# A change to a kernel

A Trainium2 kernel in raw Bass for eight cores. Each change is traced through the code before it is run; then its result is given, and at the end why.

## The inputs

From the reference program:

~~~python
D_MODEL = 1024
BATCH = 1
SEQ = 512
DEPTH = 1
N_META = 16
N_HEADS = 16
N_KV_HEADS = 4
HEAD_DIM = 64
Q_GROUP = N_HEADS // N_KV_HEADS
WINDOW = 128
BLOCK = 128
SSM_WIDTH = D_MODEL // 2
SSM_GROUP_CH = 16
SSM_GROUPS = SSM_WIDTH // SSM_GROUP_CH
SSM_STATE = 64
N_DIR = 2
DT_MIN = 1e-3
DT_MAX = 1e-1
D_FF = 2816
EPS = 1e-6
NEG = -1e30
ATTN_Q = N_HEADS * HEAD_DIM
ATTN_KV = N_KV_HEADS * HEAD_DIM
SPLITS = [ATTN_Q, ATTN_Q + ATTN_KV, ATTN_Q + 2 * ATTN_KV,
          ATTN_Q + 2 * ATTN_KV + SSM_WIDTH,
          ATTN_Q + 2 * ATTN_KV + SSM_WIDTH + D_MODEL]
IN_COLS = ATTN_Q + 2 * ATTN_KV + SSM_WIDTH + 2 * D_MODEL
kernel_name = "hybrid_s5_swa_macaron_encoder"
~~~

The reference program's inputs, by name, type and shape, before any split over the cores:

~~~text
x: float32 [1, 512, 1024]
meta_tokens: float32 [16, 1024]
ffn1_norm: float32 [1, 1024]
ffn1_w_gate: float32 [1, 1024, 2816]
ffn1_w_up: float32 [1, 1024, 2816]
ffn1_w_down: float32 [1, 2816, 1024]
mix_norm: float32 [1, 1024]
w_in: float32 [1, 1024, 4096]
ssm_lam_re: float32 [1, 2, 32, 64]
ssm_lam_im: float32 [1, 2, 32, 64]
ssm_log_dt: float32 [1, 2, 32]
ssm_b_re: float32 [1, 2, 32, 64, 16]
ssm_b_im: float32 [1, 2, 32, 64, 16]
ssm_c_re: float32 [1, 2, 32, 16, 64]
ssm_c_im: float32 [1, 2, 32, 16, 64]
ssm_d: float32 [1, 512]
ssm_w_glu: float32 [1, 512, 512]
attn_sink: float32 [1, 16]
w_branch_ssm: float32 [1, 512, 1024]
w_branch_attn: float32 [1, 1024, 1024]
w_out: float32 [1, 1024, 1024]
ffn2_norm: float32 [1, 1024]
ffn2_w_gate: float32 [1, 1024, 2816]
ffn2_w_up: float32 [1, 1024, 2816]
ffn2_w_down: float32 [1, 2816, 1024]
final_norm: float32 [1024]
~~~

## The kernel

This version passes the check below. Parts that the changes do not touch are left out, as marked.

~~~python
import math
from contextlib import ExitStack
import numpy as np
import concourse.bass as bass
from concourse import mybir
F32 = mybir.dt.float32
F32R = mybir.dt.float32r
ALU = mybir.AluOpType
ACT = mybir.ActivationFunctionType
AX = mybir.AxisListType
CORES = 8
P = 128
D = 1024
KD = D // P
SEQ, META = 512, 16
T = META + SEQ
OWN = SEQ // CORES
PAIR = 2 * OWN
FULL = T // P
REST = T - FULL * P
FF = 2816
KF = FF // P
FH = KF // 2
HALF = T // 2
EPS = 1e-6
# ... lines 26 to 31 stand in the diff
KS = SSM // P
GB = P // CH
CHUNK = 8
NCH = T // CHUNK
OCH = OWN // CHUNK
PCH = 72
COL_Q, COL_K, COL_V = 0, HEADS * DH, (HEADS + KVH) * DH
COL_U = (HEADS + 2 * KVH) * DH
# ... lines 40 to 47 left out
TILES = HEADS // 2
# ... lines 49 to 57 left out
C_K = C_U + 2
C_V = C_K + 1
# ... lines 60 to 71 left out
ACC_BANK = [2, 3, 3, 3, 3, 3, 3, 1, 2, 3, 0, 1, 2] + [j % 2 for j in range(UP2)] + [2, 3]
# ... lines 73 to 91 left out
    slot, before, last = [], [], {}
# ... lines 93 to 97 left out
        before.append(last.get(n, OPENED[n] if n in (S_HI, S_HI + 1, S_X) else None))
# ... lines 99 to 107 left out
class Chain:
    def __init__(self, eng, sem):
        self.eng, self.sem, self.n = eng, sem, 0
    def __call__(self, ins):
        self.n += 1
        ins.then_inc(self.sem, 1)
        self.eng.wait_ge(self.sem, self.n)
def after(eng, sem, n):
    if n > 0:
        eng.wait_ge(sem, n)
def build(nc, tokens, key_distance, ssm_mask, ffn1_norm, ffn1_w_gate, ffn1_w_up, ffn1_w_down, mix_norm, w_in,
# ... lines 119 to 121 left out
    with ExitStack() as ctx:
        def sb(name, shape, dt=F32, stack=ctx):
            return stack.enter_context(nc.sbuf_tensor(name, shape, dt))
        def sem(name):
            return ctx.enter_context(nc.semaphore(name))
        with ExitStack() as s0:
            xh = sb("xh", [P, KD, T], F32R, s0)
            xl = sb("xl", [P, KD, T], F32R, s0)
        x_area = sb("x_area", [P, 2 * KD * T - CW])
        x_slot = sb("x_slot", [P, CW])
        at = 0
        def over_x(*shape):
            nonlocal at
            n = int(np.prod(shape))
            part = x_area[:, at:at + n]
            at += n
            dims = "abcd"[:len(shape)]
            return part.rearrange(f"p ({' '.join(dims)}) -> p {' '.join(dims)}", **dict(zip(dims, shape)))
# ... lines 140 to 155 stand in the diff
        with ExitStack() as s0:
            wh = sb("wh", [P, 2, CW], F32R, s0)
        wh_slot = sb("wh_slot", [P, 2, CW])
        ident = sb("ident", [P, P])
        fold = sb("fold", [P, OWN])
        ones = sb("ones", [P, P])
        gains = sb("gains", [P, 4, KD])
# ... lines 163 to 169 stand in the diff
        negslope = sb("negslope", [P, TILES])
        negsink = sb("negsink", [P, TILES])
        prm = sb("prm", [P, PRM_ROWS, GROUPS])
        mask = sb("mask", [P, NCH])
        h_own = sb("h_own", [P, KD, OWN])
        sums = sb("sums", [P, 2 * GB * PCH])
# ... lines 176 to 181 stand in the diff
        PS = ctx.enter_context(nc.psum_tensor("PS", [P, 8, 512], F32))
        with ExitStack() as s1:
            hT = sb("hT", [P, KD, T], stack=s1)
            gh = sb("gh", [P, FH, T], F32R, s1)
            gl = sb("gl", [P, FH, T], F32R, s1)
            t1 = sb("t1", [P, 2, T], stack=s1)
            t2 = sb("t2", [P, 2, T], stack=s1)
# ... lines 189 to 193 left out
            cpw = sb("cpw", [P, 2, GROUPS, CHUNK], stack=s1)
# ... lines 195 to 203 left out
        dt_raw = kern_row[0:GROUPS, 3 * P:3 * P + 2]
        power_tmp = [kern_row[:, (4 + q) * P:(5 + q) * P] for q in (0, 1)]
        with ExitStack() as s2:
            scan_tmp = sb("scan_tmp", [P, 4, GB, NCH], stack=s2)
            ta, tb = scan_tmp[:, 0:2], scan_tmp[:, 2:4]
            uT = scan_tmp[:].rearrange("p q g k -> p (q g k)").rearrange("p (b s k) -> p b s k", b=KS, s=CHUNK)
            U = sb("U", [P, GROUPS, NCH], stack=s2)
            w1b = sb("w1b", [P, 2, 2, GB, P], stack=s2)
            cpb = sb("cpb", [P, 2, 2, GB, P], stack=s2)
            toep = sb("toep", [P, 2, GB, P], stack=s2)
            eb = sb("eb", [P, 2, 2, GB, PCH], stack=s2)
            decay = sb("decay", [P, 2, GB, NCH], stack=s2)
            sin_ = sb("sin_", [P, 2, 2, GB, NCH], stack=s2)
# ... lines 217 to 228 stand in the diff
            arg = sb("arg", [P, KS * OWN], stack=s2)
            z = sb("z", [P, KS * OWN], stack=s2)
            sig = sb("sig", [P, KS, OWN], stack=s2)
            ysf = sb("ysf", [P, KS, OWN], stack=s2)
            mg = sb("mg", [P, 2, 2, KD // 2, OWN], stack=s2)
            sqo = sb("sqo", [P, KD, OWN], stack=s2)
            yas = sb("yas", [P, KD, OWN], stack=s2)
            f1 = sb("f1", [P, 2, 2, OWN], stack=s2)
            ssq_o = sb("ssq_o", [P, OWN], stack=s2)
            var_o = sb("var_o", [P, 1], stack=s2)
            rstd_o = sb("rstd_o", [P, 1], stack=s2)
            sb("to_w1b", [P, 2 * GROUPS * NCH - 3664], stack=s2)
            more = sb("more", [P, MORE + 1, CW], stack=s2)
# ... lines 242 to 248 stand in the diff
        phase_dram = nc.dram_tensor("phase_kept", [KS, P, 2 * GB * PCH], F32, kind="Internal").ap()
        toep_dram = nc.dram_tensor("toep_kept", [KS, CHUNK, CH, GB, P], F32, kind="Internal").ap()
        u_dram = nc.dram_tensor("u_regroup", [KS, GB, CH, CHUNK, NCH], F32, kind="Internal").ap()
        x_loaded = [sem("x_loaded0"), sem("x_loaded1")]
        gain_loaded, const_loaded, lam_loaded = (sem(n) for n in ("gain_loaded", "const_loaded", "lam_loaded"))
        consts_made, lam_dt, lam_tr = sem("consts_made"), sem("lam_dt"), sem("lam_tr")
        act_small, act_small_done, powers_ready = sem("act_small"), sem("act_small_done"), sem("powers_ready")
        dve_chain, pool_chain = sem("dve_chain"), sem("pool_chain")
        w_loaded = [sem(f"w_loaded{slot}") for slot in range(N_SLOTS)]
        w_hi, w_lo, chunk_done = sem("w_hi"), sem("w_lo"), sem("chunk_done")
        half_loaded = sem("half_loaded")
        x_tr, x_copied = sem("x_tr"), sem("x_copied")
        norms = [{k: sem(f"{k}_{n}") for k in ("sq_ready", "xh_ready", "sum_ready", "xl_ready", "ssq_mm", "var_ready",
                                               "rcol_ready", "diag_ready", "bcast_mm", "rstd_ready")} for n in (0, 1)]
        gate_mm, gate_scaled, silu_done, up_scaled, gg_ready, gh_ready, gl_ready, down_added = (sem(n) for n in (
            "gate_mm", "gate_scaled", "silu_done", "up_scaled", "gg_ready", "gh_ready", "gl_ready", "down_added"))
        (ssm_in, ct_mm, ct_ev, bb_ready, w1t_ready, w1t_mm, w1_ev, phase_ready, kernels_ready, lag_mm, lag_ev,
         krow_mm, krow_ev, lag0_ready, w1_kept, cp_kept, phase_kept, toep_kept) = (sem(n) for n in (
            "ssm_in", "ct_mm", "ct_ev", "bb_ready", "w1t_ready", "w1t_mm", "w1_ev", "phase_ready", "kernels_ready",
            "lag_mm", "lag_ev", "krow_mm", "krow_ev", "lag0_ready", "w1_kept", "cp_kept", "phase_kept", "toep_kept"))
        u_mm, u_ready, k_mm, k_ready, v_ready = (sem(n) for n in ("u_mm", "u_ready", "k_mm", "k_ready", "v_ready"))
        u_out, u_in = ([sem(f"{n}{i}") for i in (0, 1)] for n in ("u_out", "u_in"))
        xo_ready, q_ready = sem("xo_ready"), sem("q_ready")
        w1_in, cp_in, toep_in, phase_in = ([sem(f"{n}{par}") for par in (0, 1)] for n in (
            "w1_in", "cp_in", "toep_in", "phase_in"))
        decay_ready = sem("decay_ready")
        (sin_mm, sin_ev, sx_ready, u_own_ready, y_mm, y_rows, y_turned, y_ev, gelu_arg, gelu_exp, z_ready, picks_made
         ) = (sem(n) for n in (
# ... lines 277 to 284 stand in the diff
               for n in (2, 3)]
        silu2, gg2 = sem("silu2"), sem("gg2")
        down2_half, bcast_o_mm, stored = sem("down2_half"), sem("bcast_o_mm"), sem("stored")
        block = ctx.enter_context(nc.Block())
        F, B = slice(0, STATE), slice(STATE, P)
        def tile(t):
            return slice(t * P, min((t + 1) * P, T))
        def x_bank(k):
            return k + 1 if k < KD - 1 else 2
        def pair_of(bank):
            return PS[:, bank:bank + 2, 0:HALF]
        def in_halves(row):
            return row.rearrange("p (a n) -> p a n", a=2)
        def ssm_banks(c):
            part = c % (FH + KD)
            if part >= FH:
                return [2, 3, 6, 7]
            first = 4 * (1 - (c // (FH + KD) * FH + part) % 2)
# ... lines 303 to 310 stand in the diff
            for s in (w1_kept, cp_kept, phase_kept):
                eng.wait_ge(s, 16 * KS)
            eng.wait_ge(toep_kept, 16 * CHUNK * KS)
# ... lines 314 to 323 left out
            return more[:, n - S_MORE] if n < S_KEYS else keys_slot[:]
        def hi(c):
            return wh[:, c % 2]
# ... lines 327 to 333 stand in the diff
        def _(sp):
            def weight_chunk(c, parts, first_half=None):
                if BEFORE[c] is not None:
                    sp.wait_ge(chunk_done, BEFORE[c] + 1)
                elif S_ADDED <= SLOT[c] < S_HI:
                    all_kept(sp)
                elif S_MORE <= SLOT[c] < S_SCAN:
                    sp.wait_ge(sin_mm, 2 * KS)
                elif S_SCAN <= SLOT[c] < S_KEYS:
                    sp.wait_ge(y_mm, KS)
                elif SLOT[c] == S_KEYS:
                    sp.wait_ge(pv_mm, TILES)
                if first_half is not None:
                    sp.dma_start(*first_half).then_inc(half_loaded, 16)
                for dst, src in parts:
# ... lines 349 to 355 stand in the diff
            for half in (0, 1):
                cols = slice(half * D // 2, (half + 1) * D // 2)
                sp.dma_start(x_nat[0:REST, FULL, cols], tokens[FULL * P:T, cols]).then_inc(x_loaded[half], 16)
                sp.dma_start(x_nat[:, 0:FULL, cols], tokens[0:FULL * P, cols].rearrange("(t p) n -> p t n", p=P)
# ... lines 360 to 410 left out
            for h, part in enumerate(HALVES):
                sp.wait_ge(own[1]["xn_ready"], h + 1)
                sp.dma_start(out.rearrange("k p n -> p k n")[:, part], xn[:, part]).then_inc(stored, 16)
            sp.wait_ge(stored, 32)
        @block.gpsimd
        def _(pool):
# ... lines 417 to 433 left out
            def powers(tab, re, im):
# ... lines 435 to 438 left out
                for w in (1, 2, 4):
                    o = [prm[:, q + w + 1:q + 2 * w + 1] for q in (tab, tab + 9)]
                    lo = [prm[:, q + 1:q + w + 1] for q in (tab, tab + 9)]
# ... lines 442 to 451 left out
            pool.memset(ones[:], 1.0)
# ... lines 453 to 458 left out
            for t in range(TILES):
                for b in (0, 1):
                    slope = float(np.float32(2.0 ** (-8.0 * (2 * t + b + 1) / HEADS)))
                    step(pool.memset(negslope[b * OWN:(b + 1) * OWN, t:t + 1], -slope))
            pool.wait_ge(lam_loaded, 48)
            pool.tensor_copy(lam_raw[:, 2], dt_raw.unsqueeze(2).to_broadcast([GROUPS, 2, STATE])
# ... lines 465 to 471 stand in the diff
                    for dr in (0, 1):
                        pool.dma_start(c_raw[:, ri, dr * STATE:(dr + 1) * STATE],
                                       c_par[0, dr].rearrange("g c p -> (g c) p")[i * P:(i + 1) * P, :]
                                       ).then_inc(ssm_in, 16)
                for ri, b_par in enumerate((ssm_b_re, ssm_b_im)):
# ... lines 477 to 480 left out
            for k in range(KD):
                pool.wait_ge(norms[0]["sq_ready"], k + 1)
                pool.wait_ge(norms[0]["sum_ready"], k + 1)
                pool.tensor_tensor(ssum, ssum, t1[:, k % 2], ALU.add).then_inc(norms[0]["sum_ready"], 1)
# ... lines 485 to 570 left out
            def output_kernels_in(i):
                after(pool, y_mm, i - 1)
# ... lines 573 to 575 left out
            pool.wait_ge(chunk_done, C_U)
# ... lines 577 to 579 left out
            input_kernel_in(0)
            phases_in(0)
            for s in u_in:
# ... lines 583 to 593 stand in the diff
            phases_in(3)
            spread_decay(3)
            output_kernels_in(2)
            output_kernels_in(3)
            for s in own:
                pool.wait_ge(s["var_ready"], 1)
                pool.tensor_tensor(rstd_o[:], var_o[:], expo[:], ALU.pow).then_inc(s["rstd_ready"], 1)
        @block.tensor
        def _(pe):
# ... lines 603 to 610 left out
            def stand(bank, c, t0, nk, x_hi, x_lo, ready=None, from_k=0, beside=None):
                for k in range(nk):
                    if ready is not None:
                        pe.wait_ge(ready, from_k + k + 1)
                    cols = slice((t0 + k) * P, (t0 + k + 1) * P)
# ... lines 616 to 637 left out
            def sum_squares(n):
                s = norms[n]
                pe.wait_ge(s["sum_ready"], KD + 1)
                for t in range(FULL + 1):
                    cols = tile(t)
# ... lines 643 to 699 left out
            def up_chunk(f):
# ... lines 701 to 741 left out
                stand(4 * b + 2, c, KD, KD, xh, xl, beside=beside).then_inc(chunk_done, 1)
            def down_chunk(half, m):
# ... lines 744 to 758 left out
                stand(down_bank(half, m), c, 0, FH, gh, gl, gl_ready if m == 0 else None, half * FH, beside
                      ).then_inc(chunk_done, 1)
# ... lines 761 to 780 left out
            for j in (0, 1):
                c = C_U + j
                chunk_ready(c)
                for t in (0, 1):
# ... lines 785 to 788 left out
                    stand(2 * bt, c, t * KD, KD, xh, xl, norms[1]["xl_ready"] if bt == 0 else None
                          ).then_inc(chunk_done if t else u_mm, 1)
# ... lines 791 to 795 left out
            chunk_ready(C_K)
            for a in (0, 1):
                pe.wait_ge(u_ready, a + 1)
# ... lines 799 to 809 stand in the diff
                if n == 1:
                    pe.wait_ge(q_ready, 1)
                turn(B_Q + n)
            def own_chunk(n, k):
                c = C_Q + 2 * n + k
                chunk_ready(c)
                if k == 0:
# ... lines 817 to 820 left out
                    after(pe, gates_ev, n - 2)
                stream(ACC_BANK[B_Q + n], c, lambda j: xo[:, 4 * k + j, :], 4, k == 0, k == 1).then_inc(chunk_done, 1)
# ... lines 823 to 848 left out
            def turn_y(n):
                pe.wait_ge(y_rows, n + 1)
                for t in range(CHUNK):
                    for h in (0, 1):
                        o = PS[h * OWN:(h + 1) * OWN, 5, n * P:(n + 1) * P].rearrange("p (r t k) -> p r t k", r=2, t=CHUNK)
                        ins = pe.matmul(o[:, :, t, :], y_row[:, n, t * 4 * CH:(t + 1) * 4 * CH], row_pick[:, h::2, :],
                                        start=True, stop=True)
                ins.then_inc(y_turned, 1)
            def scores(t):
                a, b, rp = t // 4, t // 2 % 2, t % 2
# ... lines 859 to 895 stand in the diff
            own_chunk(1, 0)
            turn_own(0)
            own_chunk(1, 1)
# ... lines 899 to 910 left out
            own_chunk(4, 0)
            own_chunk(4, 1)
            ssm_output(1)
# ... lines 914 to 925 stand in the diff
                    turn_y(1)
                if t < 2:
                    own_chunk(5, t)
                if t == 2:
                    turn_own(5)
                if t == TILES - 2:
# ... lines 932 to 934 left out
                    stream(ACC_BANK[B_GLU], C_GLU, lambda j: z[:, j * OWN:(j + 1) * OWN], KS, True, True
                           ).then_inc(chunk_done, 1)
# ... lines 937 to 939 left out
            pe.wait_ge(yas_ready, 1)
            pe.wait_ge(biased, TILES)
            for n in (0, 1):
                b = B_BA + n
                for a in (0, 1):
                    c = C_BA + 2 * n + a
                    chunk_ready(c)
                    stream(ACC_BANK[b], c, lambda j: yas[:, a * QG + j, :], QG, a == 0, a == 1).then_inc(chunk_done, 1)
# ... lines 948 to 950 left out
            for n in (0, 1):
                b = B_BS + n
                chunk_ready(C_BS + n)
                stream(ACC_BANK[b], C_BS + n, lambda j: ysf[:, j, :], KS, True, True).then_inc(chunk_done, 1)
# ... lines 955 to 957 left out
            for k in (0, 1):
                pe.wait_ge(mg_ready, k + 1)
                for n in (0, 1):
                    c = C_OUT + 2 * k + n
                    chunk_ready(c)
                    stream(ACC_BANK[B_OUT + n], c, lambda j: mg[:, k, 0, j, :], 4, k == 0, k == 1,
                           B_OUT if k == 1 and n == 1 else None).then_inc(chunk_done, 1)
# ... lines 965 to 972 left out
            for j in range(UP2):
                b = B_UP2 + j
                for k in (0, 1):
# ... lines 976 to 981 left out
                    stream(ACC_BANK[b], c, lambda i: xn[:, 4 * k + i, :], 4, k == 0, k == 1).then_inc(chunk_done, 1)
# ... lines 983 to 991 left out
            for j in range(KF // 2 - 1):
# ... lines 993 to 997 left out
                ins.then_inc(chunk_done, 1)
# ... lines 999 to 1008 left out
            down_part(last, 1, 1).then_inc(chunk_done, 1)
# ... lines 1010 to 1020 left out
        def _(act):
            def tn(k):
                return prm[:, k]
            def split_hi(c):
                after(act, chunk_done, c - 1)
                act.wait_ge(w_loaded[SLOT[c]], LOAD * FILLS[c])
                act.activation(hi(c)[:, 0:words(c)], raw(c)[:, 0:words(c)], ACT.Copy).then_inc(w_hi, 1)
            def evacuate(b):
                if b == B_DOWN2:
                    act.wait_ge(down2_half, 1)
                else:
                    act.wait_ge(chunk_done, BLOCK_END[b] + 1)
                after(act, tr_mm, b - 1)
                dst, src = ev[:, b % 2], PS[:, ACC_BANK[b], :]
                if b < B_GATE:
                    dst = dst.rearrange("p (r b d) -> p r b d", b=2, r=QG)
                    src = src.rearrange("p (b r d) -> p r b d", b=2, r=QG)
                act.activation(dst, src, ACT.Copy).then_inc(ev_ready, 1)
# ... lines 1039 to 1046 left out
            def rstd_out(n):
                act.wait_ge(norms[n]["bcast_mm"], 1)
                act.activation(rstd_b[:, 0:FULL * P], PS[:, 6, :], ACT.Copy)
                act.activation(rstd_b[:, FULL * P:T], PS[:, 7, 0:REST], ACT.Copy).then_inc(norms[n]["rstd_ready"], 1)
            def ssm_kernels(c, stages):
                banks = ssm_banks(c)
                for i, stage in ssm_slots(c):
# ... lines 1054 to 1060 left out
                    if stage == 4:
                        act.wait_ge(w1t_mm, i + 1)
                        after(act, toep_kept, 16 * CHUNK * i)
                        for ri in (0, 1):
                            act.activation(w1[:, ri].rearrange("p (a g) n -> p a (g n)", a=2),
                                           PS[:, banks[2 * ri]:banks[2 * ri] + 2, :], ACT.Copy).then_inc(w1_ev, 1)
                    if stage == 6:
# ... lines 1068 to 1072 left out
                        act.activation(lag0, PS[:, banks[1], 0:P], ACT.Copy).then_inc(lag_ev, 1)
# ... lines 1074 to 1089 left out
            def up_step(f):
# ... lines 1091 to 1093 left out
                if f == 0:
                    act.wait_ge(lam_tr, 1)
                    act.activation(prm[:, LR:LI + 1].rearrange("p q g -> p (q g)"), PS[:, 5, 0:2 * GROUPS], ACT.Copy)
                    act.activation(tn(DT), PS[:, 5, 2 * GROUPS:3 * GROUPS], ACT.Exp).then_inc(act_small_done, 1)
# ... lines 1098 to 1105 left out
                if f == FH:
                    act.wait_ge(chunk_done, c_down(0, KD - 1) + 1)
                act.activation(gh[:, f % FH, :], t2[:, b], ACT.Copy).then_inc(gh_ready, 1)
# ... lines 1109 to 1123 left out
            for k in range(KD):
# ... lines 1125 to 1127 left out
                if k == 3:
                    act.wait_ge(half_loaded, 16)
                    act.activation(hi(0)[:, 0:KD * P], raw(0)[:, 0:KD * P], ACT.Copy).then_inc(w_hi, 1)
                if k == 6:
                    act.wait_ge(w_loaded[SLOT[0]], LOAD)
                    act.activation(hi(0)[:, KD * P:CW], raw(0)[:, KD * P:CW], ACT.Copy).then_inc(w_hi, 1)
# ... lines 1134 to 1167 left out
            def state_inputs(i):
                after(act, sx_ready, i - 1)
                for ri, bank in ((0, 6), (1, 0)):
                    act.wait_ge(sin_mm, 2 * i + ri + 1)
                    def src(part):
                        return PS[part, bank:bank + 2, 0:4 * NCH].rearrange("p a (g k) -> p a g k", g=4)
                    def dst(part, cols):
                        return sin_[part, i % 2, ri, :, cols].rearrange("p (a g) k -> p a g k", a=2)
                    act.activation(dst(F, slice(0, NCH - OCH)), src(F)[:, :, :, OCH:NCH], ACT.Copy).then_inc(sin_ev, 1)
                    act.activation(dst(F, slice(NCH - OCH, NCH)), src(F)[:, :, :, 0:OCH], ACT.Copy).then_inc(sin_ev, 1)
                    act.activation(dst(B, slice(None, None, -1)), src(B), ACT.Copy).then_inc(sin_ev, 1)
            def queries(a):
                act.wait_ge(tr_mm, a + 1)
                act.activation(qT[:, a].rearrange("p r n -> p (r n)"), PS[:, 4, TR_COL[a]:TR_COL[a] + QG * OWN], ACT.Copy,
                               scale=DH ** -0.5).then_inc(q_ready, 1)
            def gates_out(n):
                act.wait_ge(tr_mm, B_GATE + n + 1)
                act.activation(gsig[:, 4 * n:4 * (n + 1), :].rearrange("p m n -> p (m n)"),
                               PS[:, TR_BANK[B_GATE + n], 0:4 * OWN], ACT.Copy).then_inc(gates_ev, 1)
            def y_out(n):
                act.wait_ge(y_mm, 2 * n + 2)
                act.wait_ge(picks_made, 1)
                for g in range(4):
                    ins = act.activation(y_row[:, n, :].rearrange("p (t g c) -> p g t c", t=CHUNK, g=4)[:, g],
                                         PS[:, Y_BANK[n], g * P:(g + 1) * P].rearrange("p (t c) -> p t c", t=CHUNK),
                                         ACT.Copy, scale=group_pick[:, g:g + 1])
                ins.then_inc(y_rows, 1)
            def exps(t):
                act.wait_ge(negm_ready, t + 1)
                row = sc[:, t % 3, :]
# ... lines 1198 to 1208 stand in the diff
            queries(0)
            evacuate(B_Q + 1)
            state_inputs(0)
# ... lines 1212 to 1225 left out
            act.activation(y1[:], PS[:, 5, 0:KS * OWN], ACT.Copy).then_inc(y_ev, 1)
            act.activation(arg[:], PS[:, 5, 0:KS * OWN], ACT.Square).then_inc(y_ev, 1)
            for t in range(TILES):
                if t + 1 < TILES:
                    exps(t + 1)
                if t == 2:
                    evacuate(B_GATE + 3)
                if t == 3:
# ... lines 1234 to 1240 stand in the diff
                if t == TILES - 1:
                    evacuate(B_GLU)
            act.wait_ge(pv_mm, TILES)
            act.activation(yas[:], PS[:, 4, :].rearrange("p (m n) -> p m n", m=KD), ACT.Copy).then_inc(yas_ready, 1)
# ... lines 1245 to 1249 left out
            for j in range(UP2):
                act.wait_ge(tr_mm, B_UP2 + j + 1)
                after(act, gg2, j - 1)
# ... lines 1253 to 1257 left out
        def _(ve):
            link = Chain(ve, dve_chain)
# ... lines 1260 to 1278 left out
            def norm_step(n, k):
# ... lines 1280 to 1282 left out
                if n == 1:
                    ve.wait_ge(s["sum_ready"], k + 1)
                    ve.tensor_tensor(ssum, ssum, sq, ALU.add).then_inc(s["sum_ready"], 1)
# ... lines 1286 to 1289 left out
            def token_var(n):
# ... lines 1291 to 1293 left out
                ve.tensor_scalar(var[0:REST, FULL:FULL + 1], PS[0:REST, 4, FULL:FULL + 1], 1.0 / D, EPS,
                                 ALU.mult, ALU.add).then_inc(s["var_ready"], 1)
# ... lines 1296 to 1390 left out
            def up_step(f):
# ... lines 1392 to 1406 left out
                ve.wait_ge(chunk_done, c + 1)
# ... lines 1408 to 1416 left out
            def down_step(half, m):
# ... lines 1418 to 1420 left out
                ve.wait_ge(chunk_done, c + 1)
# ... lines 1422 to 1429 left out
            for k in range(KD):
# ... lines 1431 to 1435 left out
                ve.tensor_copy(hT[:, k, 0:FULL * P], PS[:, x_bank(k), :]).then_inc(x_copied, 1)
# ... lines 1437 to 1466 left out
            def u_tile(bt):
                for h in (0, 1):
                    ins = ve.tensor_tensor(
                        uT[:, bt, :, h * (NCH // 2):(h + 1) * (NCH // 2)].rearrange("p s k -> p k s"),
                        PS[:, 2 * bt + h, 0:HALF].rearrange("p (k s) -> p k s", s=CHUNK),
                        rstd_b[:, h * HALF:(h + 1) * HALF].rearrange("p (k s) -> p k s", s=CHUNK), ALU.mult)
                ins.then_inc(u_ready, 1)
            ve.wait_ge(u_mm, 1)
            u_tile(0)
# ... lines 1476 to 1481 stand in the diff
            u_tile(3)
            split_lo(C_V)
            tt(xo[:], h_own[:], rstd_b[:, 0:OWN].unsqueeze(1).to_broadcast([P, KD, OWN]), ALU.mult)
            ve.tensor_tensor(xo[:], xo[:], gains[:, 1, :].unsqueeze(2).to_broadcast([P, KD, OWN]), ALU.mult
                             ).then_inc(xo_ready, 1)
            for a in (0, 1):
                if a:
                    ve.wait_ge(chunk_done, C_K + 1)
                else:
                    ve.wait_ge(k_mm, 1)
                ve.tensor_tensor(in_halves(kT[:, a]), pair_of(2 * a), in_halves(rstd_b[:]), ALU.mult
                                 ).then_inc(k_ready, 1)
            def scan(i):
# ... lines 1495 to 1508 left out
                link(ins)
                after(ve, y_mm, i - 1)
                for part, src in ((F, slice(0, OCH)), (B, slice(None, None, -1))):
                    ve.tensor_tensor(sx[part, par, 0], tu[part, 0, 0, :, src], tu[part, 0, 1, :, src], ALU.subtract)
                    ins = ve.scalar_tensor_tensor(out=sx[part, par, 1], in0=tu[part, 1, 0, :, src], scalar=-1.0,
                                                  in1=tu[part, 1, 1, :, src], op0=ALU.mult, op1=ALU.subtract)
                ins.then_inc(sx_ready, 1)
            for i in range(KS):
                scan(i)
                if i == 0:
                    ve.wait_ge(chunk_done, C_V + 1)
                    picks = ident[:].rearrange("p (q g k) -> p q g k", q=4, g=4)
# ... lines 1521 to 1533 stand in the diff
                                             in1=negsink[:, t:t + 1], op0=ALU.mult, op1=ALU.min))
                ve.tensor_tensor(sk[:, t:t + 1], negm[:, t:t + 1], negsink[:, t:t + 1], ALU.subtract
                                 ).then_inc(negm_ready, 1)
            def normalised(t):
                ve.wait_ge(exp_done, t + 1)
                tt(den[:, t:t + 1], rs[:, t:t + 1], sk[:, t:t + 1], ALU.add)
                link(ve.reciprocal(den[:, t:t + 1], den[:, t:t + 1]))
                ve.tensor_scalar(sc[:, t % 3], sc[:, t % 3], den[:, t:t + 1], None, ALU.mult).then_inc(p_ready, 1)
# ... lines 1542 to 1545 left out
            for t in range(TILES):
                normalised(t)
                if t + 2 < TILES:
                    maxima(t + 2)
                if t == 1:
                    ve.wait_ge(y_ev, 2)
                    link(ve.scalar_tensor_tensor(out=arg[:], in0=arg[:], scalar=1.0 / GELU_CUBIC, in1=y1[:], op0=ALU.add,
                                                 op1=ALU.mult))
                    ve.tensor_scalar(arg[:], arg[:], -EXP_RANGE / GELU_SCALE, None, ALU.max).then_inc(gelu_arg, 1)
                if t == 2:
                    ve.wait_ge(gelu_exp, 1)
# ... lines 1557 to 1565 stand in the diff
            for h in (0, 1):
                ve.wait_ge(tr_mm, B_BS + h + 1)
                ve.wait_ge(gates_sig, 1)
                link(ve.tensor_tensor(mg[:, h], gsig.rearrange("p (b m) n -> p b m n", b=2)[:, :, HALVES[h], :],
                                      PS[:, 6 + h, :].rearrange("p (b m n) -> p b m n", b=2, m=KD // 2), ALU.mult))
                ve.tensor_tensor(mg[:, h, 0], mg[:, h, 0], mg[:, h, 1], ALU.add).then_inc(mg_ready, 1)
            def own_gained(n, part):
                return ve.tensor_tensor(xn[:, part], h_own[:, part],
                                        gains[:, n + 2, part].unsqueeze(2).to_broadcast([P, part.stop - part.start, OWN]),
# ... lines 1575 to 1579 left out
            for h, part in enumerate(HALVES):
# ... lines 1581 to 1583 left out
                own_gained(0, part).then_inc(own[0]["xn_ready"], 1)
            link(ve.tensor_tensor(sqo[:], h_own[:], h_own[:], ALU.mult))
            ve.tensor_reduce(ssq_o[:], sqo[:].rearrange("p k n -> p n k"), AX.X, ALU.add).then_inc(own[0]["sq_ready"], 1)
# ... lines 1587 to 1592 left out
            def evacuate(j):
                b = B_UP2 + j
                ve.wait_ge(chunk_done, BLOCK_END[b] + 1)
# ... lines 1596 to 1603 left out
            for h, part in enumerate(HALVES):
# ... lines 1605 to 1608 left out
                ve.tensor_tensor(sqo[:, part], h_own[:, part], h_own[:, part], ALU.mult).then_inc(own[1]["sq_ready"], 1)
# ... lines 1610 to 1640 left out
    for core in range(CORES):
# ... lines 1642 to 1653 left out
~~~

## The check

Each version is built for the chip and then run in the instruction-level simulator with its race detector on. The run must end, and the outputs must be finite and agree with the reference within bounds. A version can fail by a data race, a semaphore race, a deadlock, NaN or inf, wrong values, a read of memory that it has not written, or a refusal by the build. The simulator fills memory that was never written with NaN and refuses most reads of bytes that still belong to an earlier tile.

## Change 1, to the kernel above

~~~diff
--- before.py
+++ after.py
@@ -26,6 +26,10 @@
 HALVES = [slice(0, KD // 2), slice(KD // 2, KD)]
 HEADS, KVH, DH, QG = 16, 4, 64, 4
 WINDOW = 128
+AHEAD = OWN + WINDOW
+BLOCKS = (T - WINDOW - AHEAD) // OWN + 1
+KEYS = AHEAD + BLOCKS * META + WINDOW
+KTILES = KEYS // P
 FAR = 3e32
 GROUPS, STATE, CH = 32, 64, 16
 SSM = GROUPS * CH
@@ -140,16 +144,15 @@
         ev = over_x(2, 512)
         qT = over_x(2, QG, OWN)
         gsig = over_x(2 * KD, OWN)
-        dist = over_x(T)
-        xn = dist[:, 0:KD * OWN].rearrange("p (k n) -> p k n", k=KD)
-        sc = over_x(3, T)
-        pt = over_x(2, FULL, P)
-        ptr_area = over_x(2, P)
-        ptr = ptr_area[0:REST]
-        y_row = pt.rearrange("p t j n -> p t (j n)")
+        dist_area = over_x(T)
+        dist = dist_area[:, 0:KEYS]
+        xn = dist_area[:, 0:KD * OWN].rearrange("p (k n) -> p k n", k=KD)
+        sc = over_x(3, KEYS)
+        y_row = over_x(2, 4 * P)
+        pt = y_row[:, :, 0:KEYS].rearrange("p t (j n) -> p t j n", n=P)
+        u_own = over_x(GROUPS, OCH)
         row_pick = over_x(4, OCH)
         group_pick = over_x(4)
-        u_own = ptr_area.rearrange("p t n -> p (t n)").rearrange("p (g k) -> p g k", g=GROUPS)
         with ExitStack() as s0:
             ring = sb("ring", [P, SLOTS, CW], stack=s0)
         ring_lo = sb("ring_lo", [P, SLOTS, CW], F32R)
@@ -163,7 +166,7 @@
         dskip = sb("dskip", [P, KS])
         own_group = sb("own_group", [P, GB, CH])
         rstd_b = sb("rstd_b", [P, T])
-        rcol = sb("rcol", [P, FULL + 1])
+        rcol = sb("rcol", [P, FULL + 3])
         var = sb("var", [P, FULL + 1])
         expo = sb("expo", [P, 1])
         first_copy = sb("first_copy", [P, 1])
@@ -176,6 +179,7 @@
         ssum, sq = sums[:, 0:T], sums[:, T:2 * T]
         phase = sums[:].rearrange("p (q g k) -> p q g k", q=2, g=GB)
         diag = sb("diag", [P, FULL + 1, P])
+        rk = diag[0:1, 0, :]
         raw_row = diag[:].rearrange("p t n -> p (t n)")
         c_raw = raw_row[:, 0:2 * P].rearrange("p (q n) -> p q n", q=2)
         b_raw = raw_row[:, 2 * P:4 * P].rearrange("p (q g c) -> p q g c", q=2, g=GB)
@@ -217,12 +221,15 @@
             tu = sb("tu", [P, 2, 2, GB, OCH], stack=s2)
             sx = sb("sx", [P, 2, 2, GB, OCH], stack=s2)
             kT = sb("kT", [P, 2, T], stack=s2)
-            vt = sb("vt", [P, FULL + 1, KVH * DH], stack=s2)
+            vt = sb("vt", [P, KTILES, KVH * DH], stack=s2)
             mx = sb("mx", [P, TILES], stack=s2)
             negm = sb("negm", [P, TILES], stack=s2)
             sk = sb("sk", [P, TILES], stack=s2)
             rs = sb("rs", [P, TILES], stack=s2)
             den = sb("den", [P, TILES], stack=s2)
+        with ExitStack() as s2:
+            sb("to_toep", [P, 4 * GB * NCH + GROUPS * NCH + 8 * GB * P], stack=s2)
+            xk = [sb(f"xk_{n}", [P, KD, P], F32R, s2) for n in ("hi", "lo")]
         xo = sums[:, 0:KD * OWN].rearrange("p (k n) -> p k n", k=KD)
         with ExitStack() as s2:
             y1 = sb("y1", [P, KS * OWN], stack=s2)
@@ -242,7 +249,6 @@
             ggs = sb("ggs", [P, KF, OWN], stack=s2)
             sb("to_kT", [P, 480], stack=s2)
             keys_slot = sb("keys_slot", [P, CW], stack=s2)
-            sb("to_end", [P, 328], stack=s2)
             added = sb("added", [P, ADDED, CW], stack=s2)
         w1_dram = nc.dram_tensor("w1_kept", [KS, P, 2 * GB * P], F32, kind="Internal").ap()
         cp_dram = nc.dram_tensor("cp_kept", [KS, P, 2 * GB * P], F32, kind="Internal").ap()
@@ -277,8 +283,8 @@
             "sin_mm", "sin_ev", "sx_ready", "u_own_ready", "y_mm", "y_rows", "y_turned", "y_ev", "gelu_arg", "gelu_exp",
             "z_ready", "picks_made"))
         ev_ready, tr_mm, gates_ev, gates_sig = sem("ev_ready"), sem("tr_mm"), sem("gates_ev"), sem("gates_sig")
-        (s_mm, biased, negm_ready, exp_done, p_ready, t_mm, pt_act, pt_dve, pv_mm, yas_ready, dist_in) = (
-            sem(n) for n in ("s_mm", "biased", "negm_ready", "exp_done", "p_ready", "t_mm", "pt_act", "pt_dve",
+        (s_mm, biased, negm_ready, exp_done, p_ready, t_mm, pt_act, xk_ready, rk_mm, rk_ready, pv_mm, yas_ready, dist_in) = (
+            sem(n) for n in ("s_mm", "biased", "negm_ready", "exp_done", "p_ready", "t_mm", "pt_act", "xk_ready", "rk_mm", "rk_ready",
                              "pv_mm", "yas_ready", "dist_in"))
         glu_sig, ysf_ready, mg_ready = (sem(n) for n in ("glu_sig", "ysf_ready", "mg_ready"))
         own = [{k: sem(f"own_{k}_{n}") for k in ("sq_ready", "ssq_mm", "var_ready", "rstd_ready", "xn_ready")}
@@ -303,8 +309,14 @@
             return [first, first + 1, first + 2, first + 3]
         def down_bank(half, m):
             return 4 * ((m + 1 + half) % 2)
-        def score_banks(t):
-            return 0 if t % 2 == 0 else 6
+        def score_bank(t):
+            return (0, 6, 1, 7)[t % 4]
+        def key_pieces(row):
+            blocks = row[..., AHEAD:AHEAD + BLOCKS * OWN].rearrange("p (b n) -> p b n", n=OWN)[:, :, 0:META]
+            return row[..., 0:AHEAD], blocks, row[..., T - WINDOW:T]
+        def of_keys(row):
+            blocks = row[..., AHEAD:KEYS - WINDOW].rearrange("p (b n) -> p b n", n=META)
+            return row[..., 0:AHEAD], blocks, row[..., KEYS - WINDOW:KEYS]
         def words(c):
             return FH * P if c < C_U and c % (FH + KD) >= FH else CW
         def all_kept(eng):
@@ -327,7 +339,9 @@
         def left(c):
             return ring_lo[:, SLOT[c]]
         def value_at(t):
-            return (4 + t // 2, t % 2 * KVH * DH) if t < FULL else (3, 0)
+            return (4 + t // 2, t % 2 * KVH * DH)
+        def value_rstd(t):
+            return rcol[:, (0, FULL + 1, FULL + 2)[t]:(1, FULL + 2, FULL + 3)[t]]
         def kview(w):
             return w.rearrange("(k p) n -> p k n", p=P)
         @block.sync
@@ -349,7 +363,8 @@
                     sp.dma_start(dst, src).then_inc(w_loaded[SLOT[c]], LOAD // len(parts))
                 if c == DIST_AFTER:
                     for b in (0, 1):
-                        sp.dma_start(dist[b * OWN:(b + 1) * OWN, :], key_distance).then_inc(dist_in, 16)
+                        for dst, src in zip(of_keys(dist[b * OWN:(b + 1) * OWN, :]), key_pieces(key_distance)):
+                            sp.dma_start(dst, src).then_inc(dist_in, 16)
             def cols_of(c, first, n, w, k0, nk, col):
                 return (raw(c)[:, first:first + nk * n].rearrange("p (k n) -> p k n", k=nk),
                         kview(w)[:, k0:k0 + nk, col:col + n])
@@ -465,7 +480,7 @@
                              ).then_inc(lam_dt, 1)
             def token_rstd(n):
                 pool.wait_ge(norms[n]["var_ready"], 1)
-                pool.tensor_tensor(rcol[:], var[:], expo[:].to_broadcast([P, FULL + 1]), ALU.pow
+                pool.tensor_tensor(rcol[:, 0:FULL + 1], var[:], expo[:].to_broadcast([P, FULL + 1]), ALU.pow
                                    ).then_inc(norms[n]["rcol_ready"], 1)
             def state_params(i):
                 for ri, c_par in enumerate((ssm_c_re, ssm_c_im)):
@@ -583,11 +598,11 @@
                 pool.wait_ge(s, 16 * CHUNK)
             input_kernel_in(1)
             phases_in(1)
+            pool.wait_ge(chunk_done, C_V + 1)
             output_kernels_in(0)
             input_kernel_in(2)
             output_kernels_in(1)
             input_kernel_in(3)
-            pool.wait_ge(chunk_done, C_V + 1)
             pool.tensor_copy(u_own, U[:, :, 0:OCH]).then_inc(u_own_ready, 1)
             phases_in(2)
             spread_decay(2)
@@ -799,11 +814,12 @@
                 stand(2 * a, C_K, a * KD, KD, xh, xl).then_inc(chunk_done if a else k_mm, 1)
             nv = KVH * DH
             def value_tile(t):
-                cols = tile(t)
                 bank, o = value_at(t)
+                back = slice(T - WINDOW, T)
+                of_hi, of_lo = ((xh[:, :, 0:P], xl[:, :, 0:P]), xk, (xh[:, :, back], xl[:, :, back]))[t]
                 for k in range(KD):
-                    for n, (xt, w) in enumerate(((xh, hi(C_V)), (xh, left(C_V)), (xl, hi(C_V)))):
-                        ins = pe.matmul(PS[0:cols.stop - cols.start, bank, o:o + nv], xt[:, k, cols],
+                    for n, (xt, w) in enumerate(((of_hi, hi(C_V)), (of_hi, left(C_V)), (of_lo, hi(C_V)))):
+                        ins = pe.matmul(PS[:, bank, o:o + nv], xt[:, k, :],
                                         w[:, k * nv:(k + 1) * nv], start=k == 0 and n == 0, stop=k == KD - 1 and n == 2)
                 return ins
             def turn_own(n):
@@ -859,37 +875,36 @@
                 part = slice(b * DH, (b + 1) * DH)
                 if t == 0:
                     pe.wait_ge(sin_ev, 6 * KS)
-                after(pe, biased, t - 1)
+                after(pe, biased, t - 3)
                 q = qT[part, a, 2 * rp:2 * rp + 2, :].rearrange("p r n -> p (r n)")
-                for h in (0, 1):
-                    ins = pe.matmul(PS[:, score_banks(t) + h, 0:HALF], q, kT[part, a, h * HALF:(h + 1) * HALF],
-                                    start=True, stop=True)
+                for dst, keys in zip(of_keys(PS[:, score_bank(t), 0:KEYS]), key_pieces(kT[part, a])):
+                    ins = pe.matmul(dst, q, keys, start=True, stop=True)
                 ins.then_inc(s_mm, 1)
             def turn_probs(t):
                 pe.wait_ge(p_ready, t + 1)
-                if t == 0:
-                    pe.wait_ge(y_ev, 2)
                 after(pe, pt_act, t)
-                after(pe, pt_dve, t)
-                for j in range(FULL):
-                    pe.transpose(PS[:, 2, tile(j)], sc[:, t % 3, tile(j)], ident[:])
-                pe.transpose(PS[0:REST, 5, 0:P], sc[:, t % 3, tile(FULL)], ident[:]).then_inc(t_mm, 1)
+                for j in range(KTILES):
+                    ins = pe.transpose(PS[:, 2, tile(j)], sc[:, t % 3, tile(j)], ident[:])
+                ins.then_inc(t_mm, 1)
             def values(t):
                 a, b, rp = t // 4, t // 2 % 2, t % 2
                 pe.wait_ge(pt_act, t + 1)
-                pe.wait_ge(pt_dve, t + 1)
                 o = PS[b * DH:(b + 1) * DH, 4, a * 256 + rp * P:a * 256 + (rp + 1) * P]
                 dims = slice((2 * a + b) * DH, (2 * a + b + 1) * DH)
-                for j in range(FULL):
-                    pe.matmul(o, vt[:, j, dims], pt[:, t % 2, j, :], start=j == 0, stop=False)
-                pe.matmul(o, vt[0:REST, FULL, dims], ptr[:, t % 2, :], start=False, stop=True).then_inc(pv_mm, 1)
+                for j in range(KTILES):
+                    ins = pe.matmul(o, vt[:, j, dims], pt[:, t % 2, j, :], start=j == 0, stop=j == KTILES - 1)
+                ins.then_inc(pv_mm, 1)
             pe.wait_ge(u_ready, KS)
             pe.wait_ge(k_ready, 1)
             chunk_ready(C_V)
             pe.wait_ge(k_ready, 2)
-            for t in range(FULL):
-                value_tile(t)
-            value_tile(FULL).then_inc(chunk_done, 1)
+            pe.wait_ge(xk_ready, 1)
+            for n, row in enumerate((rk, rstd_b[0:1, T - WINDOW:T])):
+                ins = pe.matmul(PS[:, 5, 256 + n:257 + n], row, ones[0:1, 0:1], start=True, stop=True)
+            ins.then_inc(rk_mm, 1)
+            for t in range(KTILES):
+                ins = value_tile(t)
+            ins.then_inc(chunk_done, 1)
             pe.wait_ge(xo_ready, 1)
             own_chunk(0, 0)
             own_chunk(0, 1)
@@ -914,12 +929,14 @@
             scores(0)
             scores(1)
             ssm_output(2)
+            scores(2)
+            scores(3)
             turn_y(0)
             turn_own(4)
             ssm_output(3)
             for t in range(TILES):
-                if t + 2 < TILES:
-                    scores(t + 2)
+                if t + 4 < TILES:
+                    scores(t + 4)
                 if t:
                     values(t - 1)
                 else:
@@ -1198,11 +1215,13 @@
                 act.activation(row, row, ACT.Exp, bias=negm[:, t:t + 1], accum_out=rs[:, t:t + 1])
                 act.activation(sk[:, t:t + 1], sk[:, t:t + 1], ACT.Exp).then_inc(exp_done, 1)
             def values_out():
+                act.wait_ge(rk_mm, 1)
                 act.wait_ge(chunk_done, C_V + 1)
-                for t in range(FULL + 1):
-                    n = tile(t).stop - tile(t).start
+                act.activation(rcol[:, FULL + 1:FULL + 3], PS[:, 5, 256:258], ACT.Copy).then_inc(rk_ready, 1)
+                act.wait_ge(rk_ready, 1)
+                for t in range(KTILES):
                     bank, o = value_at(t)
-                    ins = act.activation(vt[0:n, t, :], PS[0:n, bank, o:o + KVH * DH], ACT.Copy, scale=rcol[0:n, t:t + 1])
+                    ins = act.activation(vt[:, t, :], PS[:, bank, o:o + KVH * DH], ACT.Copy, scale=value_rstd(t))
                 ins.then_inc(v_ready, 1)
             values_out()
             evacuate(B_Q)
@@ -1234,7 +1253,7 @@
                     gates_out(3)
                 act.wait_ge(t_mm, t + 1)
                 after(act, pv_mm, t - 1)
-                act.activation(pt[:, t % 2].rearrange("p j n -> p (j n)"), PS[:, 2, :], ACT.Copy).then_inc(pt_act, 1)
+                act.activation(pt[:, t % 2].rearrange("p j n -> p (j n)"), PS[:, 2, 0:KEYS], ACT.Copy).then_inc(pt_act, 1)
                 if t == 1:
                     act.wait_ge(gelu_arg, 1)
                     act.activation(arg[:], arg[:], ACT.Exp, scale=-GELU_SCALE).then_inc(gelu_exp, 1)
@@ -1476,6 +1495,13 @@
             ve.wait_ge(chunk_done, C_U + 1)
             u_tile(1)
             split_lo(C_K)
+            for dst, src in zip(xk, (xh, xl)):
+                ve.tensor_copy(dst[:, :, 0:OWN], src[:, :, P:AHEAD])
+                blocks = src[:, :, AHEAD:AHEAD + BLOCKS * OWN].rearrange("p k (b n) -> p k b n", n=OWN)[:, :, :, 0:META]
+                ve.tensor_copy(dst[:, :, OWN:P].rearrange("p k (b n) -> p k b n", n=META), blocks)
+            ve.tensor_copy(rk[:, 0:OWN], rstd_b[0:1, P:AHEAD])
+            ve.tensor_copy(rk[:, OWN:P].rearrange("p (b n) -> p b n", n=META), key_pieces(rstd_b[0:1])[1]
+                           ).then_inc(xk_ready, 1)
             ve.wait_ge(u_mm, 2)
             u_tile(2)
             ve.wait_ge(chunk_done, C_U + 2)
@@ -1521,13 +1547,13 @@
                     ve.tensor_reduce(row_pick, picks.rearrange("p q g k -> p q k g"), AX.X, ALU.add)
                     ve.tensor_reduce(group_pick, picks.rearrange("p q g k -> p g q k"), AX.XY, ALU.add
                                      ).then_inc(picks_made, 1)
-            ve.wait_ge(dist_in, 32)
+            ve.wait_ge(dist_in, 96)
             link(ve.tensor_scalar(negsink[:], negsink[:], -1.0, None, ALU.mult))
             def maxima(t):
                 ve.wait_ge(s_mm, t + 1)
                 after(ve, t_mm, t - 2)
-                link(ve.scalar_tensor_tensor(out=in_halves(sc[:, t % 3]), in0=in_halves(dist), scalar=negslope[:, t:t + 1],
-                                             in1=pair_of(score_banks(t)), op0=ALU.mult, op1=ALU.add))
+                link(ve.scalar_tensor_tensor(out=sc[:, t % 3], in0=dist, scalar=negslope[:, t:t + 1],
+                                             in1=PS[:, score_bank(t), 0:KEYS], op0=ALU.mult, op1=ALU.add))
                 ve.sem_inc(biased, 1)
                 link(ve.tensor_reduce(mx[:, t:t + 1], sc[:, t % 3], AX.X, ALU.max))
                 link(ve.scalar_tensor_tensor(out=negm[:, t:t + 1], in0=mx[:, t:t + 1], scalar=-1.0,
@@ -1557,9 +1583,6 @@
                     ts(arg[:], arg[:], 1.0, ALU.add)
                     link(ve.reciprocal(arg[:], arg[:]))
                     ve.tensor_tensor(z[:], y1[:], arg[:], ALU.mult).then_inc(z_ready, 1)
-                ve.wait_ge(t_mm, t + 1)
-                after(ve, pv_mm, t - 1)
-                ve.tensor_copy(ptr[:, t % 2], PS[0:REST, 5, 0:P]).then_inc(pt_dve, 1)
             ve.wait_ge(glu_sig, 1)
             ve.tensor_tensor(by_time(ysf[:]), z[:].rearrange("p (b t k) -> p b t k", b=KS, t=CHUNK), sig[:].rearrange("p b (t k) -> p b t k", t=CHUNK), ALU.mult
                              ).then_inc(ysf_ready, 1)
~~~

### Trace

1. The diff, hunk by hunk.
 - Constants AHEAD, BLOCKS, KEYS, KTILES.
 - `over_x` carving: `dist`, `sc`, `y_row`, `pt`, `u_own` move or shrink and `ptr` goes.
 - `rcol` gets 7 columns; `rk` is a row of `diag`.
 - `vt` shrinks to 3 tiles, `xk` is laid over `toep`, `to_end` goes, so `added` moves.
 - Semaphores `xk_ready`, `rk_mm`, `rk_ready` replace `pt_dve`.
 - Score bank per tile (0, 6, 1, 7), key pieces, `value_at`, `value_rstd`.
 - Six distance DMAs.
 - `pow` on 5 columns of `rcol`.
 - Pool's C_V wait moves earlier.
 - PE: value tiles, scores, probabilities, values, two rk matmuls, scores four ahead.
 - ACT: `values_out`, 384-column `pt` copy.
 - DVE: `xk`/`rk` copies, `dist_in` 96, one-bank `maxima`, `ptr` copy removed.

2. Key selection. AHEAD = 192; BLOCKS = 208//64 + 1 = 4; KEYS = 192 + 64 + 128 = 384; KTILES = 3. The pieces are columns 0:192, then 192:208, 256:272, 320:336, 384:400, then 400:528. They do not overlap. If each core's row starts at its own tokens, META sits at 512 - 64c: 512 and 448 fall in the tail, 384, 320, 256, 192 in the blocks, 128 and 64 in the head. Window keys are 0:192 and 400:528. Every key needed is present once.

3. Do values match that order? Tile 0 is columns 0:128. Tile 1 is `xk`: 0:64 from `src[:, :, P:AHEAD]` (128:192), 64:128 from the four blocks. Tile 2 is 400:528. This is the order of `of_keys`, so probability tile j meets value tile j. `dist` uses the same split.

4. x_area offsets in words: ev 0, qT 1024, gsig 1536, dist 2560, sc 3088 to 4240, y_row to 5264, u_own to 5520, row_pick to 5552, group_pick to 5556. The old carving ended later, at 5988. Does `u_own`, now inside xl, get written too soon? Pool copies it after `pool.wait_ge(chunk_done, C_V + 1)`, and the last xl reader is the C_V value tile. Closed. DVE writes the picks after the same count.

5. `pt` shares `y_row`, as before. ACT writes pt(0) after t_mm 1; on PE `turn_y(1)` at t = 0 precedes turn_probs(0), and PE matmuls complete in order. Closed.

6. Overlay of `xk`. scan_tmp 2112 + U 2112 + w1b 4096 + cpb 4096 = 12416, and the filler is 2112 + 2112 + 8192 = 12416. xk takes 2048 words, exactly `toep`. Earlier occupant: gl spans 10032 to 15840; its readers, the down matmuls, precede C_U's chunk, and DVE copies after `ve.wait_ge(chunk_done, C_U + 1)`. Later occupant: toep DMAs in output_kernels_in(0), now behind C_V + 1. The PE path to C_V needs u_ready, k_ready, xk_ready and weights, none from Pool's later loads, so that move makes no cycle.

7. Tail of SBUF. kT starts at 20448, vt at 21504, now ending 22272; five 8-word tensors end at 22312. The filler 4224 + 7·2048 + 1408 + 480 = 20448 puts keys_slot at 20448:22496, and `added` now starts there instead of 22824. Added does not touch den. Does keys_slot now cover mx..den while live? Its load waits `pv_mm, TILES`; pv_mm 8 follows p_ready 8, which follows the last use of all five. Closed. `added` reaches 328 words lower into the first phase; its load waits all_kept. The exact old tenant is in left-out lines.

8. `rk` is diag row 0. DVE used rstd_b in u_tile before, so the broadcast that read diag has finished. PE waits xk_ready, incremented by the last of the FIFO copies. The matmul has K = 1, M = 128, N = 1, legal, writing bank 5 columns 256 and 257. Bank 5's earlier reader is u_tile(2), covered by u_ready 4. value_tile(2) then starts in bank 5 columns 0:256. Does its start flag spoil 256:258? The Trainium skill's PSUM page says first_mm clears bits over the bank, not data, so both finished columns survive. ACT waits rk_mm and C_V + 1 before reading, so PE is not writing that bank. ACT writes rcol 5:7, waits rk_ready for its own result, then scales tiles by columns 0, 5, 6. Pool's `pow` matches its 5-column `var`.

9. Scores. Each is three matmuls into one bank, 384 columns, disjoint and all started; bits only are cleared. scores(2) and scores(3) need banks 1 and 7, previously already written by scores(0) and scores(1) as pairs, after `sin_ev 6*KS`. No earlier reader remains. scores(t+4) waits biased t + 1, meaning maxima(t) has read that bank: t = 0 waits 1, t = 3 waits 4. Does it deadlock? maxima(0) and maxima(1) come before the loop by the left-out prologue; maxima(t+2) needs t_mm t, produced by PE's preceding trip. At t = 3, maxima(3) comes in DVE trip 1. No cycle.

10. Later users of banks 0, 1, 6, 7: B_BA waits biased 8. Any earlier turn after turn_probs(6) is covered because p_ready 7 comes after maxima(7) on DVE.

11. Removed waits. turn_probs(0) lost `y_ev 2`, which protected bank 5; ptr no longer uses it. Could another bank 5 or bank 2 writer have leaned on it? Y rows are read before y_rows 2, awaited by turn_y(1). From trip 1, PE waits pt_act 1, which follows ACT's y1 and arg reads in its FIFO. A possible leftover is a gate turned into bank 2 by turn_own(4); TR_BANK and ACT's lines are left out, so no finding there.

12. Values: K = 128 for j = 0..2, start at 0, stop at 2, pt_act the only needed wait. ACT's copy waits t_mm and pv_mm t - 1, so the parity reuse holds. sc ring: maxima(t) waits t_mm t - 2, right for three slots.

13. dist_in: 2 halves × 3 pieces × 16 = 96, matched. The new copies have at most three free dimensions; the biased op takes one PSUM tensor input, legal on VectorE.

14. No printed line yields a fault. The riskiest access is xk over toep, closed by Pool's earlier `pool.wait_ge(chunk_done, C_V + 1)`; the residual risk is the removed y_ev wait and the moved `added` base, both against unseen lines. The forecast is a pass.

Verdict before the run: it passes the check (chance of passing: 77 in 100).

### Result

The version passed the check. It also gave the right result on a Trainium2 chip.

## Why change 1 passed

A near version failed with a data race:

~~~text
PsumBankConflict: PSUM bank conflict (core 0): PE WRITE(PS) and the earlier Activation READ(PS) both use PSUM bank 5, partitions 0-31, and nothing orders them: the earlier instruction is Activation instruction #189 and engine PE is only synchronized with Activation instructions through #180.
Prior Instruction I-5931 : ACT Activation wait:S[rk_mm]>=1 out=[dt.float32@rcol_set+5:[[7, 128], [1, 2]]] in=[dt.float32@PS_set+2816:[[4096, 128], [1, 2]], 0, 1, 0] func=ActivationFunctionType.Copy  update:S[rk_ready]++1
[cut]
~~~

From that version to this one:

~~~diff
--- before.py
+++ after.py
@@ -1217,7 +1217,7 @@
             def values_out():
                 act.wait_ge(rk_mm, 1)
+                act.wait_ge(chunk_done, C_V + 1)
                 act.activation(rcol[:, FULL + 1:FULL + 3], PS[:, 5, 256:258], ACT.Copy).then_inc(rk_ready, 1)
                 act.wait_ge(rk_ready, 1)
-                act.wait_ge(chunk_done, C_V + 1)
                 for t in range(KTILES):
                     bank, o = value_at(t)
~~~

The place where the near version broke is PSUM bank 5. PE puts two reciprocal columns there with `PS[:, 5, 256 + n:257 + n]` and signals `rk_mm`. It goes straight on to the value tiles without waiting for ACT. `value_at(2)` gives bank 5, columns 0:256, so PE writes the same bank while ACT may be reading columns 256:258. Different columns do not help: the Trainium skill's PSUM page counts an overlap per bank and quadrant, not per address.

In `values_out`, `act.wait_ge(rk_mm, 1)` proves only that the columns exist. `act.wait_ge(chunk_done, C_V + 1)` before the Copy holds ACT until the last value tile has completed, since matmuls complete in order.

The near version has that wait after the Copy and after `rk_ready`. Its message names a read at `PS_set+2816`, which is 5 × 512 + 256, with update `S[rk_ready]++1`, against a PE write in bank 5. The printed part of the message does not name the PE instruction; in the code the next PE writes into bank 5 after the two columns are those of `value_tile(2)`. The deciding rule is in the message and on the PSUM page. The columns' data survives the later start flag, because `first_mm` clears bits over the bank, not data.

The trace in hindsight. The forecast was right. Step 8 decided it: it found the two columns and `value_tile(2)` sharing bank 5 and closed the overlap with the C_V + 1 wait. Step 14 ranked `xk` over `toep` as riskier, though the near run failed at bank 5. Step 2 rested on an assumed token rotation, step 7 on unprinted values of `CW` and `MORE` and on an unseen old tenant, and step 9 on a left-out prologue. Step 11 left the bank 2 turn open because `TR_BANK` is not printed. The pass settles the doubts about the moved `added` base and the removed `y_ev` wait for the simulator, and the chip run gave the right result.

To carry over. When a small result is parked in spare columns of a PSUM bank that PE goes on to fill, check that its reader on another engine waits for the last matmul into that bank, not only for the one that made the result, or that PE waits for the reader before it fills the bank.
